# A change to a kernel

A Trainium2 kernel in raw Bass. Each change is traced through the code before it is run; then its result is given, and at the end why.

## The inputs

From the reference program:

~~~python
D_MODEL = 1024
BATCH = 1
SEQ = 1024
DEPTH = 1
N_ATTN_HEADS = 8
ATTN_HEAD_DIM = 64
N_KV_GROUPS = 2
Q_LORA_RANK = 256
N_IDX_HEADS = 8
IDX_HEAD_DIM = 64
TOPK_MAX = 256
Q_BLOCK = 128
N_BUCKETS = 32
MAX_DISTANCE = 128
N_REC_HEADS = 4
REC_HEAD_DIM = 128
CHUNK = 64
FFN_HIDDEN = -(-8 * D_MODEL // (3 * 256)) * 256
ATTN_WIDTH = N_ATTN_HEADS * ATTN_HEAD_DIM
KV_WIDTH = N_KV_GROUPS * ATTN_HEAD_DIM
IDX_Q_WIDTH = N_IDX_HEADS * IDX_HEAD_DIM
REC_WIDTH = N_REC_HEADS * REC_HEAD_DIM
IN_SPLITS = [Q_LORA_RANK, KV_WIDTH, KV_WIDTH, IDX_HEAD_DIM, N_IDX_HEADS,
             REC_WIDTH, REC_WIDTH, REC_WIDTH, REC_WIDTH, 2 * D_MODEL]
IN_WIDTH = sum(IN_SPLITS)
IN_POINTS = [int(p) for p in np.cumsum(IN_SPLITS)[:-1]]
EPS = 1e-6
kernel_name = "hybrid_dsa_hgrn2_gated_block"
_drawn_inputs = setup_inputs
def setup_inputs(seed: int = 0) -> dict:
    key = jax.random.key(seed)
    ks = jax.random.split(key, 20)
    f32 = jnp.float32
    def w(k, shape, fan_in):
        return jax.random.normal(k, shape, f32) * (fan_in ** -0.5)
    def gain(k, shape):
        return 1.0 + 0.02 * jax.random.normal(k, shape, f32)
    return {
        "x": jax.random.normal(ks[0], (BATCH, SEQ, D_MODEL), f32),
        "c": jax.random.normal(ks[1], (BATCH, D_MODEL), f32),
        "w_ada": w(ks[2], (DEPTH, D_MODEL, 6 * D_MODEL), D_MODEL),
        "b_ada": 0.02 * jax.random.normal(ks[3], (DEPTH, 6 * D_MODEL), f32),
        "norm1_w": gain(ks[4], (DEPTH, D_MODEL)),
        "w_in": w(ks[5], (DEPTH, D_MODEL, IN_WIDTH), D_MODEL),
        "q_norm_w": gain(ks[6], (DEPTH, Q_LORA_RANK)),
        "w_uq": w(ks[7], (DEPTH, Q_LORA_RANK, ATTN_WIDTH), Q_LORA_RANK),
        "w_uq_idx": w(ks[8], (DEPTH, Q_LORA_RANK, IDX_Q_WIDTH), Q_LORA_RANK),
        "rel_bias": 0.5 * jax.random.normal(ks[9], (N_BUCKETS, N_ATTN_HEADS), f32),
        "lb_logits": 0.5 * jax.random.normal(ks[10], (DEPTH + 1, REC_WIDTH), f32),
        "rec_norm_w": gain(ks[11], (DEPTH, REC_HEAD_DIM)),
        "w_branch_attn": w(ks[12], (DEPTH, ATTN_WIDTH, D_MODEL), ATTN_WIDTH),
        "w_branch_rec": w(ks[13], (DEPTH, REC_WIDTH, D_MODEL), REC_WIDTH),
        "w_out": w(ks[14], (DEPTH, D_MODEL, D_MODEL), D_MODEL),
        "norm2_w": gain(ks[15], (DEPTH, D_MODEL)),
        "w_ffn_gate": w(ks[16], (DEPTH, D_MODEL, FFN_HIDDEN), D_MODEL),
        "w_ffn_up": w(ks[17], (DEPTH, D_MODEL, FFN_HIDDEN), D_MODEL),
        "w_ffn_down": w(ks[18], (DEPTH, FFN_HIDDEN, D_MODEL), FFN_HIDDEN),
        "final_norm_w": gain(ks[19], (D_MODEL,)),
    }
def setup_inputs(seed=0):
    import zlib
    import numpy as np
    out = dict(_drawn_inputs(seed))
    spreads = {}
    factors = {'norm1_w': 5.87,
     'q_norm_w': 8.0,
     'lb_logits': 5.801,
     'rec_norm_w': 8.0,
     'norm2_w': 15.811,
     'final_norm_w': 7.777,
     'rel_bias': 6.254}
    for name, (base, spread) in spreads.items():
        noise = np.random.default_rng([zlib.crc32(name.encode()), seed]).standard_normal(out[name].shape)
        drawn = base * np.exp(spread * noise) if base else spread * noise
        out[name] = __import__('jax').numpy.asarray(drawn.astype(out[name].dtype))
    for name, factor in factors.items():
        out[name] = (out[name] * factor).astype(out[name].dtype)
    return out
~~~

## The kernel

This version passes the check below. Parts that the changes do not touch are left out, as marked.

~~~python
import math
from contextlib import ExitStack
import numpy as np
import concourse.bass as bass
from concourse import mybir
F32 = mybir.dt.float32
F32R = mybir.dt.float32r
I32 = mybir.dt.int32
U8 = mybir.dt.uint8
BF16 = mybir.dt.bfloat16
ALU = mybir.AluOpType
ACT = mybir.ActivationFunctionType
AX = mybir.AxisListType
P = 128
SEQ = 1024
D = 1024
KD = D // P
NT = SEQ // P
HALF = 512
NH = 8
HD = 64
# ... lines 22 to 28 left out
FF = 2816
KF = FF // P
# ... lines 31 to 38 left out
        self.order, self.src, self.dst, self.slot, self.full, self.free = [], {}, {}, {}, {}, {}
        self.fills, self.last = [0] * slots, [(None, None)] * slots
    def add(self, name, slot, src, dst, done, over=None):
        self.order.append(name)
        self.src[name], self.dst[name], self.slot[name] = src, dst, slot
        self.fills[slot] += len(dst) if isinstance(dst, list) else 1
        self.full[name] = 16 * self.fills[slot]
# ... lines 46 to 58 left out
def build(nc, ctx, T):
    def sb(name, shape, dt=F32):
        return ctx.enter_context(nc.sbuf_tensor(name, shape, dt))
    def sem(name):
        return ctx.enter_context(nc.semaphore(name))
    arena = sb("arena", [P, 47616])
    arena_base = nc.sbuf_base - 4 * 47616
    def rounded(name, off, *dims):
        return nc.alloc_sbuf_tensor_at(name, [P, *dims], F32R, offset=arena_base + 4 * off)
    def own(name, off, *dims):
        return nc.alloc_sbuf_tensor_at(name, [P, *dims], F32, offset=arena_base + 4 * off)[:]
    def at(off, *dims):
        n = 1
        for d in dims:
            n *= d
        ap = arena[:, off:off + n]
        if len(dims) == 2:
            ap = ap.rearrange("p (a b) -> p a b", a=dims[0])
        if len(dims) == 3:
            ap = ap.rearrange("p (a b c) -> p a b c", a=dims[0], b=dims[1])
        return ap
    A0, B0, C0, D0, E0, F0, G0, H0 = 0, 8192, 12288, 16384, 20480, 25088, 29184, 43520
# ... lines 81 to 93 left out
    cqT = at(G0 + 2048, 2, SEQ)
# ... lines 95 to 123 left out
    raw = own("raw", H0, 4, SEQ)
    w_hi = [rounded(f"w_hi{i}", o, SEQ) for i, o in enumerate((22528, 40960))]
    w_lo = [rounded(f"w_lo{i}", o + SEQ, SEQ) for i, o in enumerate((22528, 40960))]
    spill = [at(D0 + 2048 + HALF * i, HALF) for i in range(2)]
    spill_q = [at(G0 + 8192 + HALF * i, HALF) for i in range(2)]
    gate_in = [own(f"gate_in{i}", F0 + 2048 * i, 2, SEQ) for i in range(2)]
    y_tmp = own("y_tmp", G0 + 8192, 2, SEQ)
    mixT = own("mixT", B0, KD * SEQ)
    x1 = own("x1", A0, NT, D)
    mix_hi = [rounded(f"mix_hi{i}", D0 + 1024 * i, HALF) for i in range(2)]
# ... lines 134 to 151 stand in the diff
    c_act = sb("c_act", [P, KD])
    c_wide = sb("c_wide", [P, KD, P])
    mod = sb("mod", [P, 32])
    pick = sb("pick", [P, 1])
    gain1 = sb("gain1", [P, KD])
    gain2 = sb("gain2", [P, KD])
# ... lines 158 to 172 left out
    e_hi = [nc.alloc_sbuf_tensor_at(f"e_hi{i}", [P, SEQ], F32R, offset=o) for i, o in enumerate(early_at)]
    e_lo = [nc.alloc_sbuf_tensor_at(f"e_lo{i}", [P, SEQ], F32R, offset=o + 4 * SEQ) for i, o in enumerate(early_at)]
    brow = sb("brow", [NH, 384])
    rb_sb = sb("rb_sb", [NB, NH])
    bk_sb = at(E0 + 1024, 384)[0:NB, :]
# ... lines 178 to 183 stand in the diff
    far_max = sb("far_max", [P, 2])
    pp = [ctx.enter_context(nc.psum_tensor(f"pp{i}", [P, 1024], F32)) for i in range(4)]
    bank = [pp[i // 2][:, (i % 2) * 512:(i % 2) * 512 + 512] for i in range(8)]
    bias_d = nc.dram_tensor("bias_rows", [NH, 384], F32, kind="Internal").ap()
    x1_d = nc.dram_tensor("x1_rows", [SEQ, D], F32, kind="Internal").ap().rearrange("(t p) d -> t p d", p=P)
    q_d = nc.dram_tensor("queries_t", [4 * P, SEQ], F32, kind="Internal").ap()
# ... lines 190 to 195 stand in the diff
        return w[:, c0:c0 + n].rearrange("(k p) c -> p k c", p=P)
    w_in = T["w_in"][0]
# ... lines 198 to 216 left out
    pj_full = sem("pj_full")
# ... lines 218 to 262 left out
    qi_full = sem("qi_full")
# ... lines 264 to 297 left out
    raw_full = [sem(f"raw_full{i}") for i in range(4)]
    hi_ready = sem("hi_ready")
    lo_ready = sem("lo_ready")
    w_used = sem("w_used")
    st_hi = sem("st_hi")
    st_lo = sem("st_lo")
# ... lines 304 to 307 left out
    res_full = sem("res_full")
    res_gated = sem("res_gated")
    x1_ready = sem("x1_ready")
    x1_stored = [sem(f"x1_stored{i}") for i in range(2)]
    sq4_done = sem("sq4_done")
    xn2_ready = sem("xn2_ready")
    t2_full = sem("t2_full")
# ... lines 315 to 322 stand in the diff
    dn_gated = sem("dn_gated")
# ... lines 324 to 342 left out
    ADA_COLS = [0, D, HALF, D + HALF]
# ... lines 344 to 359 left out
    def plan_rows(name, cols):
        for q in range(4):
            rows = w_in[2 * q * P:2 * (q + 1) * P, :].rearrange("(k p) c -> p k c", p=P)
# ... lines 363 to 400 left out
        return ring_buf[:, s].rearrange("p k c -> p (k c)"), e_hi[e % 2][:, :], e_lo[e % 2][:, :]
# ... lines 402 to 408 stand in the diff
        return 32 * (n // 4 + 1) if n < KD else 16 * (KD // 4) + 16 * (n // 4 + 1)
    def split_hi(act, n, i=0, per=0):
        act.wait_ge(raw_full[n % 4], i * (4 * per) + raw_count(n))
        if n >= 2:
            act.wait_ge(w_used, i * per + (n - 1))
        act.activation(w_hi[n % 2][:, :], raw[:, n % 4, :], ACT.Copy).then_inc(hi_ready, 1)
    def split_lo(dve, n, i=0, per=0):
        dve.wait_ge(hi_ready, i * per + (n + 1))
        dve.tensor_tensor(w_lo[n % 2][:, :], raw[:, n % 4, :], w_hi[n % 2][:, :].bitcast(F32), ALU.subtract).then_inc(lo_ready, 1)
    def split_product(out, pairs, start=True, stop=True):
        for k, (ah, al, bh, bl) in enumerate(pairs):
            nc.tensor.matmul(out, ah, bh, start=start and k == 0, stop=False)
# ... lines 421 to 426 stand in the diff
    REC_TILES += [("gate", q, j) for q in (2, 3) for j in range(4)]
# ... lines 428 to 434 left out
    ORDER = list(reversed(range(NT)))
# ... lines 436 to 442 left out
    def _(sp):
        rows = [
# ... lines 445 to 459 left out
        def load(name):
            for signal, value in ring.free[name]:
                sp.wait_ge(signal, value)
            dst, src = ring.dst[name], ring.src[name]
# ... lines 464 to 468 left out
        def ada_columns(j):
            for q in range(4):
                src = w_ada[2 * q * P:2 * (q + 1) * P, ADA_COLS[j]:ADA_COLS[j] + HALF].rearrange("(k p) c -> p k c", p=P)
# ... lines 472 to 494 left out
        for i, part in enumerate((2, 5)):
# ... lines 496 to 540 left out
        def out_tile(i):
            n = S_WO + i
            raw_free(n)
            sp.dma_start(raw[:, n % 4, :], wo[:, i % KD, :]).then_inc(raw_full[n % 4], 16)
# ... lines 545 to 549 left out
        sp.wait_ge(w_used, KD)
        for t in range(NT):
            sp.dma_start(x1[:, t, :], x_d[t]).then_inc(x_loaded[t], 16)
        for i in range(4, 2 * KD):
            out_tile(i)
# ... lines 555 to 579 stand in the diff
        sp.dma_start(fin_row, T["final_norm_w"].rearrange("(o d) -> o d", o=1).broadcast_to([P, D])).then_inc(fin_loaded, 16)
        with sp.Fori(2, DN_LOOP) as i:
            down_steps(0, range(2, 6), i)
        down_steps(1, range(2))
        with sp.Fori(0, DN_LOOP) as i:
            down_steps(1, range(2, 6), i)
# ... lines 586 to 590 left out
    def _(pool):
# ... lines 592 to 680 left out
        for i, (b, h) in enumerate(ITEMS):
# ... lines 682 to 684 left out
            pool.tensor_tensor(near[i % 2][:, 0:n], bias8[:, h, 256 - n:256], W[b][:, P * (b + 1) - n:P * (b + 1)],
                               ALU.add).then_inc(near_ready, 1)
        for t in range(NT):
# ... lines 688 to 693 stand in the diff
            pool.tensor_tensor(x1b[:, t, :], x1b[:, t, :], res2_tmp[t % 2], ALU.add).then_inc(x2_ready, 1)
# ... lines 695 to 700 left out
    def _(act):
# ... lines 702 to 710 left out
        def split_to(last):
            while hi_done[0] <= last:
                e = hi_done[0]
                name = E_NAMES[e]
                raw_tile, hi, _ = split_views(name)
# ... lines 716 to 760 left out
        for hf in range(2):
# ... lines 762 to 766 left out
        for hf in range(2):
# ... lines 768 to 793 left out
        for hf in range(2):
# ... lines 795 to 894 left out
        for hf in range(2):
# ... lines 896 to 976 left out
        def stationary_hi(st, src):
            hi = mix_hi if st < ST_DN else hid_hi
            act.activation(hi[st % 2][:, :], src, ACT.Copy).then_inc(st_hi, 1)
        def square(t):
            act.wait_ge(x1_ready, t + 1)
            if t:
                act.wait_ge(sq4_done, t)
            act.activation(sq_tmp, x1[:, t, :], ACT.Square, accum_out=ss[:, t:t + 1]).then_inc(sq4_done, 1)
            act.dma_start(x1_d[t], x1[:, t, :]).then_inc(x1_stored[t // 4], 16)
        def root(hf):
            act.wait_ge(mean_ready, hf + 5)
            act.activation(rstd[:, 4 * hf:4 * hf + 4], ss[:, 8 + 4 * hf:12 + 4 * hf], ACT.Sqrt).then_inc(root_ready, 1)
        for i in range(2 * KD):
            th, k = divmod(i, KD)
            if i == 13:
                for t in range(4):
                    square(t)
            if i == 14:
                root(0)
# ... lines 996 to 1034 stand in the diff
                if t:
                    act.wait_ge(sq5_done, t)
# ... lines 1037 to 1042 stand in the diff
        down_steps(1, range(2))
        with act.Fori(0, 3) as i:
            down_steps(1, range(2, 6), i)
        final_sums(0)
        with act.Fori(3, DN_LOOP) as i:
            down_steps(1, range(2, 6), i)
        final_sums(1)
    @block.tensor
# ... lines 1051 to 1057 stand in the diff
        def turn4(dst, tiles):
            for c, a in enumerate(tiles):
                last = pe.transpose(dst[:, c * P:(c + 1) * P], a, ident[:, :])
            return last
# ... lines 1062 to 1094 left out
        def key_part(name, b0, ks):
            e = E[name]
            pe.wait_ge(e_lo_ready, e + 1)
            for k in ks:
                pe.wait_ge(hT_lo_first, k + 1)
                pe.wait_ge(hT_lo_second, k + 1)
                for hf in range(2):
                    cols = slice(hf * HALF, (hf + 1) * HALF)
# ... lines 1103 to 1116 left out
        def token_major(n, name, width):
            for q in range(4):
# ... lines 1119 to 1121 left out
                for t in range(NT):
                    cols = slice(t * P, (t + 1) * P)
# ... lines 1124 to 1132 left out
        def one_tile(name, g0):
            e = E[name]
            pe.wait_ge(e_lo_ready, e + 1)
            for hf in range(2):
# ... lines 1137 to 1143 left out
                cols = slice(hf * HALF, (hf + 1) * HALF)
                split_product(bank[g % 2], [(e_hi[e % 2][:, k * P:(k + 1) * P], e_lo[e % 2][:, k * P:(k + 1) * P],
                                             hT_hi[:, k, cols], hT_lo[:, k, cols]) for k in range(KD)]).then_inc(pj_full, 1)
        one_tile(("rf", 0), G_RF0)
        pe.wait_ge(cqn_ready, 1)
        for n in range(4):
            kk, hf = divmod(n, 2)
            turn4(bank[2 + n], [cq_tok[:, 4 * hf + t, kk * P:(kk + 1) * P] for t in range(4)]).then_inc(cqt_full, 1)
        use("uqi")
        w_qi = ring_uq[ring.slot["uqi"]]
        pe.wait_ge(cqt_free, 4)
        for m in range(4):
# ... lines 1156 to 1162 stand in the diff
        def query_half(x):
# ... lines 1164 to 1170 stand in the diff
                pe.wait_ge(pj_free, G_RF0 + 2)
            if p >= 2:
# ... lines 1173 to 1186 left out
        def half(x):
            name, hf = REC_TILES[x // 2], x % 2
            e, g = E[name], G_GATE[0] + x
            cols = slice(hf * HALF, (hf + 1) * HALF)
# ... lines 1191 to 1216 left out
        def rec_first(h):
# ... lines 1218 to 1224 left out
            for k in range(2):
                turn4(bank[2 + k], [zT[nz % 2][:, c * P:(c + 1) * P] for c in range(4 * k, 4 * k + 4)]).then_inc(kl_full, 1)
# ... lines 1227 to 1232 left out
        def rec_last(h):
            pe.wait_ge(lv_free, LV * h + LV)
            pe.wait_ge(state_ready, h + 1)
            for k in range(2):
                for c in range(4 * k, 4 * k + 4):
# ... lines 1238 to 1244 stand in the diff
        for i in range(16):
            last = pe.matmul(bank[2][:, i:i + 1], ada_acc[i // 8][:, i % 8 * P:(i % 8 + 1) * P], vrows[:, 0:1], start=True, stop=True)
# ... lines 1247 to 1312 left out
        def turn(i):
            b, h = ITEMS[i]
            pe.wait_ge(p_ready, i + 1)
            for k in range((b + 4) // 4):
# ... lines 1317 to 1324 left out
                turn4(out, [p_buf[i % 2][:, c * P:(c + 1) * P] for c in range(4 * k, min(4 * k + 4, b + 1))]).then_inc(pt_full, 1)
        def weigh(i):
# ... lines 1327 to 1329 left out
                pe.wait_ge(pt_free2, i + 1)
# ... lines 1331 to 1337 stand in the diff
            turn4(bank[b % 2], [attn_tok[:, m * P:(m + 1) * P] for m in range(4)]).then_inc(at_full, 1)
# ... lines 1339 to 1356 left out
        for m in range(KD):
            pe.wait_ge(lo_ready, m + 1)
            if m >= 2:
                pe.wait_ge(y_gated, m - 1)
            for r, (hi, lo) in enumerate(((attn_hi, attn_lo), (rec_hi, rec_lo))):
                for hf in range(2):
                    cols = slice(hf * HALF, (hf + 1) * HALF)
                    w = [slice((4 * r + k) * P, (4 * r + k + 1) * P) for k in range(4)]
# ... lines 1365 to 1378 stand in the diff
                    last.then_inc(full, 1)
        pe.wait_ge(y_gated, KD)
        for i in range(2 * KD):
# ... lines 1382 to 1428 stand in the diff
                down_steps(th, range(2, 6), i)
            down_steps(th, range(KF - 4, KF))
    @block.vector
    def _(dve):
# ... lines 1433 to 1763 left out
        def stationary_lo(st, src, i=0):
            hi, lo = (mix_hi, mix_lo) if st < ST_DN else (hid_hi, hid_lo)
            dve.wait_ge(st_hi, i * 4 + (st + 1))
            dve.tensor_tensor(lo[st % 2][:, :], src, hi[st % 2][:, :].bitcast(F32), ALU.subtract).then_inc(st_lo, 1)
# ... lines 1768 to 1777 left out
        def norm2(hf):
            dve.wait_ge(sq4_done, 4 * hf + 4)
            dve.tensor_scalar(ss[:, 8 + 4 * hf:12 + 4 * hf], ss[:, 4 * hf:4 * hf + 4], 1.0 / D, EPS, ALU.mult, ALU.add).then_inc(mean_ready, 1)
            dve.wait_ge(root_ready, hf + 5)
            link(dve.reciprocal(rstd[:, 8 + 4 * hf:12 + 4 * hf], rstd[:, 4 * hf:4 * hf + 4]))
            if hf == 0:
                dve.wait_ge(x1_stored[0], 16 * 4)
            for t in range(4 * hf, 4 * hf + 4):
                dve.tensor_scalar(xn2[t], x1[:, t, :], rstd[:, 8 + t:9 + t], None, ALU.mult).then_inc(xn2_ready, 1)
        for i in range(2 * KD):
            th, k = divmod(i, KD)
# ... lines 1789 to 1794 left out
            if i == KD + 1:
                gate_res(2)
# ... lines 1797 to 1846 stand in the diff
        def final_norm(hf):
            dve.wait_ge(sq5_done, 4 * hf + 4)
            dve.tensor_scalar(ss[:, 24 + 4 * hf:28 + 4 * hf], ss[:, 16 + 4 * hf:20 + 4 * hf], 1.0 / D, EPS, ALU.mult, ALU.add).then_inc(mean_ready, 1)
            dve.wait_ge(root_ready, hf + 7)
            link(dve.reciprocal(rstd[:, 24 + 4 * hf:28 + 4 * hf], rstd[:, 16 + 4 * hf:20 + 4 * hf]))
            for t in range(4 * hf, 4 * hf + 4):
                dve.scalar_tensor_tensor(x1b[:, t, :], x1b[:, t, :], rstd[:, 24 + t:25 + t], fin_row, ALU.mult, ALU.mult).then_inc(y_ready, 1)
# ... lines 1854 to 1903 left out
~~~

## The check

Each version is built for the chip and then run in the instruction-level simulator with its race detector on. The run must end, and the outputs must be finite and agree with the reference within bounds. A version can fail by a data race, a semaphore race, a deadlock, NaN or inf, wrong values, a read of memory that it has not written, or a refusal by the build. The simulator fills memory that was never written with NaN and refuses most reads of bytes that still belong to an earlier tile.

## Change 1, to the kernel above

~~~diff
--- before.py
+++ after.py
@@ -134,18 +134,27 @@
     mix_lo = [rounded(f"mix_lo{i}", D0 + 1024 * i + HALF, HALF) for i in range(2)]
     res_tmp = [own(f"res_tmp{i}", D0 + 2048 + 1024 * i, D) for i in range(2)]
     sq_tmp = own("sq_tmp", D0 + 4096, D)
-    h2_hi, h2_lo = rounded("h2_hi", 24576, KD, SEQ), rounded("h2_lo", 32768, KD, SEQ)
-    xn2 = [x1[:, t, :] for t in range(4)] + [own(f"xn2_{t}", B0 + D * t, D) for t in range(4)]
-    h2_tmp = [own(f"h2_tmp{i}", D0 + HALF * i, HALF) for i in range(2)]
-    hidT = own("hidT", A0, KF * SEQ)
+    COMBO = {2: 24576, 4: 28672, 1: 0, 3: 4096, 5: 8192, 7: 12288, 6: 16384}
+    cb_hi = {q: rounded(f"cb_hi{q}", o, 4, HALF) for q, o in COMBO.items()}
+    cb_lo = {q: rounded(f"cb_lo{q}", o + 2048, 4, HALF) for q, o in COMBO.items()}
+    cb_sum = {q: own(f"cb_sum{q}", o + 2048, 4, HALF) for q, o in COMBO.items()}
+    h2_part = [[own(f"h2_part{f}{t}", 32768 + 2048 * (f + 2 * t), 4, HALF) for t in range(2)] for f in range(2)]
+    xn2 = [x1[:, t, :] for t in range(4)] + [own(f"xn2_{t}", B0 + D * t, D) for t in range(4, NT)]
+    wp_at = [22528, 23552, 40960, 41984]
+    wp_hi = [rounded(f"wp_hi{i}", o, HALF) for i, o in enumerate(wp_at)]
+    wp_lo = [rounded(f"wp_lo{i}", o + HALF, HALF) for i, o in enumerate(wp_at)]
+    wp_sum = [own(f"wp_sum{i}", o + HALF, HALF) for i, o in enumerate(wp_at)]
+    stage = [own(f"stage{j}", 36864 + SEQ * j, SEQ) for j in range(2)]
+    hid_in = [own(f"hid_in{i}", 34816 + HALF * i, HALF) for i in range(4)]
     x1b = own("x1b", 24576, NT, D)
     hid_hi = [rounded(f"hid_hi{i}", 32768 + 1024 * i, HALF) for i in range(2)]
     hid_lo = [rounded(f"hid_lo{i}", 32768 + 1024 * i + HALF, HALF) for i in range(2)]
-    res2_tmp = [own(f"res2_tmp{i}", 34816 + 1024 * i, D) for i in range(2)]
+    res2_tmp = [own(f"res2_tmp{i}", 1024 * i, D) for i in range(2)]
     fin_row = own("fin_row", 36864, D)
     sq2_tmp = own("sq2_tmp", 37888, D)
     ring_buf = at(H0, 4, 8, P)
     ring_uq = [at(H0 + 1024 * i, 2, 512) for i in range(4)]
+    part_at = {(0, 2): at(22016, HALF), (0, 5): at(43008, HALF), (1, 5): at(20480, HALF), (1, 1): at(20992, HALF)}
     ident = sb("ident", [P, P])
     vrows = sb("vrows", [P, P])
     vcol = sb("vcol", [P, V_END])
@@ -178,6 +187,7 @@
     silu_buf = [bias8.rearrange("p h j -> p (h j)")[:, HALF * i:HALF * (i + 1)] for i in range(4)]
     g1_row = c_wide.rearrange("p k c -> p (k c)")
     g2_row = scan_gate[:, :]
+    part_at[(0, 1)], part_at[(1, 2)] = g1_row[:, 0:HALF], g1_row[:, HALF:D]
     nmax = sb("nmax", [P, 16])
     rsum = sb("rsum", [P, 16])
     rinv = sb("rinv", [P, 8])
@@ -190,6 +200,7 @@
     rg_d = nc.dram_tensor("rec_gate", [SEQ, RW], F32, kind="Internal").ap()
     g2_d = nc.dram_tensor("gate2_row", [1, D], F32, kind="Internal").ap()
     gates_d = nc.dram_tensor("gates_t", [2 * D, SEQ], F32, kind="Internal").ap()
+    hid_d = nc.dram_tensor("hidden_t", [FF, SEQ], F32, kind="Internal").ap()
     x_d = T["x"][0].rearrange("(t p) d -> t p d", p=P)
     out_d = T["out"][0].rearrange("(t p) d -> t p d", p=P)
     def wtile(w, c0, n=P):
@@ -315,8 +326,13 @@
     t2_read = sem("t2_read")
     h2_hi_ready = sem("h2_hi_ready")
     h2_ready = sem("h2_ready")
-    g_full = sem("g_full")
-    up_full = sem("up_full")
+    sum_ready = sem("sum_ready")
+    part_copied = sem("part_copied")
+    mixed = sem("mixed")
+    combined = sem("combined")
+    hid_stored = sem("hid_stored")
+    h2_sum_pool = sem("h2_sum_pool")
+    h2_sum_dve = sem("h2_sum_dve")
     silu_ready = sem("silu_ready")
     hid_ready = sem("hid_ready")
     dn_full = sem("dn_full")
@@ -402,7 +418,6 @@
     SCORED = list(range(TOPK // P, NT))
     S_WO = KD
     S_FF = S_WO + 2 * KD
-    S_DN = S_FF + 2 * KF
     ST_DN = 2 * KD
     DN_LOOP = (KF - 2) // 4
     def raw_count(n):
@@ -421,6 +436,50 @@
             nc.tensor.matmul(out, ah, bl, start=False, stop=False)
             last = nc.tensor.matmul(out, al, bh, start=False, stop=stop and k == len(pairs) - 1)
         return last
+    FF_PAIRS = KF // 2
+    FIRST = [(m, q) for q in (2, 4, 5, 1, 3, 7, 6) for m in range(2)]
+    LATER = [(m, q) for m in range(2) for q in (2, 5, 1, 4, 3, 7, 6)]
+    PER = len(FIRST)
+    S_DN = S_FF + PER * FF_PAIRS
+    PEELED, TURNS = 3, (FF_PAIRS - 3) // 2
+    WEIGHTS_OF = {1: ((0, 0), (1, 1), ALU.add), 2: ((1, 0), (1, 1), ALU.add), 3: ((0, 0),), 4: ((1, 1),), 5: ((0, 0), (0, 1), ALU.add),
+                  6: ((1, 0), (0, 0), ALU.subtract), 7: ((0, 1), (1, 1), ALU.subtract)}
+    INPUTS_OF = {1: ((0, 0), (1, 1), ALU.add), 2: ((0, 0),), 3: ((0, 1), (1, 1), ALU.subtract), 4: ((1, 0), (0, 0), ALU.subtract), 5: ((1, 1),),
+                 6: ((0, 0), (0, 1), ALU.add), 7: ((1, 0), (1, 1), ALU.add)}
+    BANK_OF = {2: 0, 5: 1, 1: 2, 4: 3, 3: 0, 7: 1, 6: 2}
+    COMBO_ORDER = [2, 4, 5, 1, 3, 7, 6]
+    COPIED = (2, 5, 1)
+    COPY_BEFORE = {3: 2, 7: 5, 6: 1}
+    STEPS_OF = {4: (0,), 3: (1,), 7: (2, 3), 6: (4, 5)}
+    def product(n):
+        p, x = divmod(n, PER)
+        m, q = (LATER if p else FIRST)[x]
+        return p, x, m, q
+    def rank(n, kinds):
+        p, x, _, _ = product(n)
+        order = LATER if p else FIRST
+        return p * 2 * len(kinds) + sum(q in kinds for _, q in order[:x + 1])
+    def copy_rank(p, m, q):
+        order = [a for a in (LATER if p else FIRST) if a[1] in COPIED]
+        return 6 * p + order.index((m, q)) + 1
+    def mix_rank(p, m, step):
+        return 4 * p + 2 * m + step
+    def steps_at(p, m, q):
+        if p == 0 and m:
+            return {7: (0, 1, 2, 3), 6: (4, 5)}.get(q, ())
+        return STEPS_OF.get(q, ())
+    def combine_rank(p, m, step):
+        order = [(a, b) for a, q in (LATER if p else FIRST) for b in steps_at(p, a, q)]
+        return 12 * p + order.index((m, step)) + 1
+    def out_part(m, s):
+        return stage[s // 2][:, s % 2 * HALF:(s % 2 + 1) * HALF] if m else silu_buf[s]
+    def ff_raw(p, i=0):
+        return i * 32 + (16 * (KD // 4) + 16 * (S_FF // 4 + p + 1))
+    def ff_weight(m, part):
+        r, c = part
+        return raw[:, 2 * m + r, c * HALF:(c + 1) * HALF]
+    def dn_raw(u, i=0):
+        return i * 32 + (ff_raw(FF_PAIRS - 1) + 32 * (u // 4 + 1))
     UNITS = 9
     LV = 9
     REC_TILES = [("gate", 0, j) for j in range(4)] + [("rf", 2), ("rq", 2)] + [("gate", 1, j) for j in range(4)] + [("rf", 3), ("rq", 3)]
@@ -555,25 +614,43 @@
         wg = T["w_ffn_gate"][0].rearrange("(k p) c -> p k c", p=P)
         wu = T["w_ffn_up"][0].rearrange("(k p) c -> p k c", p=P)
         wd = T["w_ffn_down"][0].rearrange("(f p) c -> p f c", p=P)
-        def ffn_tiles(i):
+        def ffn_tile(p, m, i=0):
             for j in range(2):
-                for m, w in enumerate((wg, wu)):
-                    n = S_FF + 2 * j + m
-                    sp.wait_ge(lo_ready, i * 4 + (n - 3))
-                    sp.dma_start(raw[:, n % 4, :].rearrange("p (k c) -> p k c", c=P), w[:, :, bass.ds(i * 256 + j * P, P)]).then_inc(raw_full[n % 4], 16)
-        ffn_tiles(0)
-        with sp.Fori(1, KF // 2) as i:
-            ffn_tiles(i)
+                sp.dma_start(raw[:, 2 * m + j, :].rearrange("p (k c) -> p k c", c=P),
+                             (wg, wu)[m][:, :, bass.ds(i * 512 + (p * 256 + j * P), P)]).then_inc(raw_full[2 * m + j], 16)
+        def store_hidden(p, i=0):
+            sp.wait_ge(hid_ready, i * 8 + (4 * p + 4))
+            for j in range(2):
+                sp.dma_start(hid_d[bass.ds(i * 512 + (p * 256 + j * P), P), :], stage[j]).then_inc(hid_stored, 16)
+        def pair_tiles(p, i=0):
+            for m in range(2):
+                sp.wait_ge(lo_ready, i * (2 * PER) + (S_FF + (PER * (p - 1) + 7 * (m + 1) if p > 1 else 13 + m)))
+                ffn_tile(p, m, i)
+            store_hidden(p - 1, i)
+        for m in range(2):
+            for j in range(2):
+                sp.wait_ge(lo_ready, S_FF + 2 * m + j - 3)
+            ffn_tile(0, m)
+        for p in range(1, PEELED):
+            pair_tiles(p)
+        with sp.Fori(0, TURNS) as i:
+            for p in range(PEELED, PEELED + 2):
+                pair_tiles(p, i)
         def down_steps(th, steps, i=0):
             for f in steps:
-                n = S_DN + th * KF + f
-                sp.wait_ge(lo_ready, i * 4 + (n - 3))
-                sp.dma_start(raw[:, n % 4, :].unsqueeze(1), wd[:, bass.ds(i * 4 + f, 1), :]).then_inc(raw_full[n % 4], 16)
-        down_steps(0, range(2))
-        with sp.Fori(0, 2) as i:
-            down_steps(0, range(2, 6), i)
+                u = th * KF + f
+                if u < 4:
+                    sp.wait_ge(lo_ready, S_DN - (7 if u < 2 else 0))
+                else:
+                    sp.wait_ge(st_lo, i * 4 + (ST_DN + u - 3))
+                sp.dma_start(raw[:, u % 4, :].unsqueeze(1), wd[:, bass.ds(i * 4 + f, 1), :]).then_inc(raw_full[u % 4], 16)
+                sp.dma_start(hid_in[u % 4], hid_d[bass.ds(i * 512 + f * P, P), th * HALF:(th + 1) * HALF]).then_inc(raw_full[u % 4], 16)
+        down_steps(0, range(4))
+        store_hidden(FF_PAIRS - 1)
+        down_steps(0, range(4, 10))
         for hf in range(2):
             sp.wait_ge(x1_stored[hf], 16 * 4)
+        sp.wait_ge(hid_stored, 32 * FF_PAIRS)
         sp.wait_ge(w_used, S_DN)
         for t in range(NT):
             sp.dma_start(x1b[:, t, :], x1_d[t]).then_inc(x_loaded[t], 16)
@@ -688,6 +765,53 @@
             pool.wait_ge(res_gated, t + 1)
             pool.wait_ge(x_loaded[t], 32)
             pool.tensor_tensor(x1[:, t, :], x1[:, t, :], res_tmp[t % 2], ALU.add).then_inc(x1_ready, 1)
+        def weight_sum(n, i=0):
+            p, x, m, q = product(n)
+            if len(WEIGHTS_OF[q]) < 3:
+                return
+            a, b, op = WEIGHTS_OF[q]
+            for r in range(2):
+                pool.wait_ge(raw_full[2 * m + r], ff_raw(p, i))
+            pool.wait_ge(w_used, i * (2 * PER) + (S_FF + n - 3 if n >= 4 else S_FF - 1))
+            pool.tensor_tensor(wp_sum[n % 4], ff_weight(m, a), ff_weight(m, b), op).then_inc(sum_ready, 1)
+        def mix_parts(p, m, i=0):
+            two, five, one = (part_at[(m, q)] for q in COPIED)
+            pool.wait_ge(part_copied, i * 12 + max(copy_rank(p, m, q) for q in COPIED))
+            if p:
+                pool.wait_ge(hid_stored if m else hid_ready, i * (64 if m else 8) + (32 if m else 4) * p)
+            pool.tensor_tensor(out_part(m, 0), one, five, ALU.subtract).then_inc(mixed, 1)
+            pool.tensor_tensor(out_part(m, 3), one, two, ALU.subtract).then_inc(mixed, 1)
+        def product_done(n, i=0):
+            p, x, m, q = product(n)
+            if x in ((3, 10) if p else (7, 10)):
+                if n == 10:
+                    pool.wait_ge(h2_sum_dve, 8)
+                mix_parts(p, int(x == 10), i)
+        def combo_sum(q, k):
+            a, b, op = INPUTS_OF[q]
+            pool.wait_ge(t2_read, 5 + k if q == 4 else 13 + k if q in (3, 6) else 9 + k)
+            if q == 3:
+                pool.wait_ge(x1_stored[1], 16 * 4)
+                pool.wait_ge(xn2_ready, NT)
+            if q in (6, 7):
+                pool.wait_ge(t2_read, 16)
+            pool.tensor_tensor(cb_sum[q][:, k, :], h2_part[a[0]][a[1]][:, k, :], h2_part[b[0]][b[1]][:, k, :], op).then_inc(h2_sum_pool, 1)
+        weight_sum(0)
+        weight_sum(1)
+        for k in range(4):
+            combo_sum(4, k)
+        for n in range(4, PEELED * PER):
+            product_done(n - 4)
+            weight_sum(n)
+            if n in (5, 7, 9, 11):
+                for k in range(2):
+                    combo_sum({5: 1, 7: 3, 9: 7, 11: 6}[n], k)
+        with pool.Fori(0, TURNS) as i:
+            for n in range(PEELED * PER, (PEELED + 2) * PER):
+                product_done(n - 4, i)
+                weight_sum(n, i)
+        for n in range(PER * FF_PAIRS - 4, PER * FF_PAIRS):
+            product_done(n)
         for t in range(NT):
             pool.wait_ge(dn_gated, t + 1)
             pool.wait_ge(x_loaded[t], 48)
@@ -996,39 +1120,74 @@
             split_hi(act, S_WO + i)
             act.wait_ge(mix_ready, k + 1)
             stationary_hi(i, mixT[:, k * SEQ + th * HALF:k * SEQ + (th + 1) * HALF])
-        split_hi(act, S_FF)
-        split_hi(act, S_FF + 1)
-        for g in range(2 * KD):
-            hf, k = divmod(g, KD)
-            if g == KD:
-                for t in range(4, NT):
-                    square(t)
-                root(1)
-            act.wait_ge(t2_read, g + 1)
-            act.activation(h2_hi[:, k, hf * HALF:(hf + 1) * HALF], h2_tmp[g % 2], ACT.Copy).then_inc(h2_hi_ready, 1)
-        def two_hidden(i):
-            for j in range(2):
-                for hf in range(2):
-                    if hf:
-                        act.wait_ge(w_used, i * 4 + (S_FF + 2 * j + 1))
-                    else:
-                        act.wait_ge(g_full, i * 2 + (j + 1))
-                    if not isinstance(i, int):
-                        act.wait_ge(hid_ready, i * 4 + (2 * j + hf - 3))
-                    act.activation(silu_buf[2 * j + hf], bank[4 * j + hf], ACT.Silu).then_inc(silu_ready, 1)
-                for m in range(2):
-                    split_hi(act, S_FF + 2 * j + m + 2, i, 4)
-        two_hidden(0)
-        with act.Fori(1, KF // 2) as i:
-            two_hidden(i)
+        def weight_hi(n, i=0):
+            p, x, m, q = product(n)
+            of = WEIGHTS_OF[q]
+            if len(of) == 3:
+                act.wait_ge(sum_ready, i * 20 + rank(n, (1, 2, 5, 6, 7)))
+                src = wp_sum[n % 4]
+            else:
+                act.wait_ge(raw_full[2 * m + of[0][0]], ff_raw(p, i))
+                act.wait_ge(w_used, i * (2 * PER) + (S_FF + n - 3 if n >= 4 else S_FF))
+                src = ff_weight(m, of[0])
+            act.activation(wp_hi[n % 4][:, :], src, ACT.Copy).then_inc(hi_ready, 1)
+        def silu(p, m_tile, t, i):
+            s = 2 * m_tile + t
+            act.wait_ge(combined, i * 24 + combine_rank(p, 0, {2: 0, 1: 1, 0: 3, 3: 5}[s]))
+            act.activation(silu_buf[s], silu_buf[s], ACT.Silu).then_inc(silu_ready, 1)
+        def product_done(n, i=0):
+            p, x, m, q = product(n)
+            act.wait_ge(w_used, i * (2 * PER) + (S_FF + n + 1))
+            if q in COPIED:
+                act.activation(part_at[(m, q)], bank[4 * m + BANK_OF[q]], ACT.Copy).then_inc(part_copied, 1)
+            if x == (6 if p else 12):
+                silu(p, 1, 0, i)
+                silu(p, 0, 1, i)
+                if p == 0:
+                    silu(p, 0, 0, i)
+            if x == 7 and p:
+                silu(p, 0, 0, i)
+            if x == (8 if p else 13):
+                silu(p, 1, 1, i)
+        def combo_hi(q, k):
+            a = INPUTS_OF[q]
+            if len(a) == 3:
+                src = cb_sum[q][:, k, :]
+                if q == 4 or k < 2:
+                    act.wait_ge(h2_sum_pool, k + 1 if q == 4 else 4 + 2 * [1, 3, 7, 6].index(q) + k + 1)
+                else:
+                    act.wait_ge(h2_sum_dve, 2 * [1, 3, 7, 6].index(q) + k - 1)
+            else:
+                src = h2_part[a[0][0]][a[0][1]][:, k, :]
+                act.wait_ge(t2_read, k + 1 if q == 2 else 9 + k)
+            act.activation(cb_hi[q][:, k, :], src, ACT.Copy).then_inc(h2_hi_ready, 1)
+        for n in range(4):
+            weight_hi(n)
+        for q in (2, 4):
+            for k in range(4):
+                combo_hi(q, k)
+        for t in range(4, NT):
+            square(t)
+        root(1)
+        for n in range(4, PEELED * PER):
+            product_done(n - 4)
+            weight_hi(n)
+            if n in (5, 7, 9, 11, 13):
+                for k in range(4):
+                    combo_hi({5: 5, 7: 1, 9: 3, 11: 7, 13: 6}[n], k)
+        with act.Fori(0, TURNS) as i:
+            for n in range(PEELED * PER, (PEELED + 2) * PER):
+                product_done(n - 4, i)
+                weight_hi(n, i)
+        def down_hi(u, i=0):
+            act.wait_ge(raw_full[u % 4], dn_raw(u, i))
+            act.wait_ge(w_used, i * 4 + (S_DN - 2 if u == 0 else S_DN + u - 1))
+            act.activation(w_hi[(u + 1) % 2][:, :], raw[:, u % 4, :], ACT.Copy).then_inc(hi_ready, 1)
         def down_steps(th, steps, i=0):
             for f in steps:
-                st = ST_DN + th * KF + f
-                if th or f >= 2:
-                    split_hi(act, S_DN + th * KF + f, i, 4)
-                else:
-                    act.wait_ge(hid_ready, 2 * KF)
-                stationary_hi(st, hidT[:, bass.ds(i * (4 * SEQ) + (f * SEQ + th * HALF), HALF)])
+                u = th * KF + f
+                down_hi(u, i)
+                stationary_hi(ST_DN + u, hid_in[u % 4])
         def final_sums(hf):
             for t in range(4 * hf, 4 * hf + 4):
                 act.wait_ge(x2_ready, t + 1)
@@ -1037,6 +1196,8 @@
                 act.activation(sq2_tmp, x1b[:, t, :], ACT.Square, accum_out=ss[:, 16 + t:17 + t]).then_inc(sq5_done, 1)
             act.wait_ge(mean_ready, hf + 7)
             act.activation(rstd[:, 16 + 4 * hf:20 + 4 * hf], ss[:, 24 + 4 * hf:28 + 4 * hf], ACT.Sqrt).then_inc(root_ready, 1)
+        for n in range(PER * FF_PAIRS - 4, PER * FF_PAIRS):
+            product_done(n)
         down_steps(0, range(2))
         with act.Fori(0, DN_LOOP) as i:
             down_steps(0, range(2, 6), i)
@@ -1051,7 +1212,7 @@
     def _(pe):
         def use(name):
             pe.wait_ge(ring_full[ring.slot[name]], ring.full[name])
-        def product(out, pairs):
+        def whole(out, pairs):
             for k, (a, b) in enumerate(pairs):
                 last = pe.matmul(out, a, b, start=(k == 0), stop=(k == len(pairs) - 1))
             return last
@@ -1156,7 +1317,7 @@
             for hf in range(2):
                 if m:
                     pe.wait_ge(qi_free, 2 * m + hf - 1)
-                product(bank[6 + hf], [(w_qi[:, k, m * P:(m + 1) * P], cqT[:, k, hf * HALF:(hf + 1) * HALF]) for k in range(2)]).then_inc(qi_full, 1)
+                whole(bank[6 + hf], [(w_qi[:, k, m * P:(m + 1) * P], cqT[:, k, hf * HALF:(hf + 1) * HALF]) for k in range(2)]).then_inc(qi_full, 1)
         pe.wait_ge(qi_free, 8)
         use("uq")
         w_q = ring_uq[ring.slot["uq"]]
@@ -1164,7 +1325,7 @@
             m, hf = divmod(x, 2)
             g = G_UQ + x
             pe.wait_ge(pj_free, g - 1)
-            product(bank[g % 2], [(w_q[:, k, m * P:(m + 1) * P], cqT[:, k, hf * HALF:(hf + 1) * HALF]) for k in range(2)]).then_inc(pj_full, 1)
+            whole(bank[g % 2], [(w_q[:, k, m * P:(m + 1) * P], cqT[:, k, hf * HALF:(hf + 1) * HALF]) for k in range(2)]).then_inc(pj_full, 1)
         for p, (b, hp) in enumerate([(b, hp) for b in SCORED for hp in range(NIH // 2)]):
             n = P * (b + 1)
             if p == 0:
@@ -1238,7 +1399,7 @@
                     pairs = [(pT_rec[:, c, :], ri_tok[:, c, h * P:(h + 1) * P])]
                     if c:
                         pairs.append((qaT[:, c * P:(c + 1) * P], states[:, c, :]))
-                    last = product(bank[2 + k][:, (c % 4) * P:(c % 4 + 1) * P], pairs)
+                    last = whole(bank[2 + k][:, (c % 4) * P:(c % 4 + 1) * P], pairs)
                 last.then_inc(ro_full, 1)
         pe.wait_ge(sc_relu, len(SCORED) * NIH)
         pe.wait_ge(ada_summed, len(LATE_STEPS) + 2)
@@ -1331,7 +1492,7 @@
             turn_of = i // NH
             if h == 0 and turn_of >= 2:
                 pe.wait_ge(attn_lo_ready, turn_of - 1)
-            product(bank[turn_of % 2][:, h * HD:(h + 1) * HD],
+            whole(bank[turn_of % 2][:, h * HD:(h + 1) * HD],
                     [(pT[i % 4][:, c, :], v_tok[:, c, (h // 4) * HD:(h // 4 + 1) * HD]) for c in range(b + 1)]).then_inc(pv_full, 1)
         def attn_out(b):
             pe.wait_ge(o_read, b + 1)
@@ -1365,14 +1526,14 @@
                     last = split_product(bank[4 * (m % 2) + 2 * r + hf],
                                          [(w_hi[m % 2][:, w[k]], w_lo[m % 2][:, w[k]], hi[:, k, cols], lo[:, k, cols]) for k in range(4)])
                 last.then_inc(w_used if r else y_full, 1)
-        def rows(n, ah, al, full, start=False, stop=False, gated=None):
+        def rows(w, ah, al, full, start=False, stop=False, gated=None):
             for t in range(4):
                 a = slice(t * P, (t + 1) * P)
                 if gated:
                     pe.wait_ge(gated[0], gated[1] + t)
                 for dh in range(2):
                     cols = slice(dh * HALF, (dh + 1) * HALF)
-                    last = split_product(bank[2 * t + dh], [(ah[:, a], al[:, a], w_hi[n % 2][:, cols], w_lo[n % 2][:, cols])], start, stop)
+                    last = split_product(bank[2 * t + dh], [(ah[:, a], al[:, a], w_hi[w][:, cols], w_lo[w][:, cols])], start, stop)
                 if t == 3:
                     last.then_inc(w_used, 1)
                 elif stop:
@@ -1382,47 +1543,42 @@
             th, k = divmod(i, KD)
             pe.wait_ge(lo_ready, S_WO + i + 1)
             pe.wait_ge(st_lo, i + 1)
-            rows(S_WO + i, mix_hi[i % 2], mix_lo[i % 2], res_full, k == 0, k == KD - 1, (res_gated, 1) if i == KD else None)
+            rows((S_WO + i) % 2, mix_hi[i % 2], mix_lo[i % 2], res_full, k == 0, k == KD - 1, (res_gated, 1) if i == KD else None)
         def turn_xn2(hf):
             pe.wait_ge(xn2_ready, 4 * hf + 4)
-            for k in range(KD):
-                g = hf * KD + k
+            for x in range(KD):
+                g, k = hf * KD + x, (x + 4 * hf) % KD
                 if g >= 4:
                     pe.wait_ge(t2_read, g - 3)
-                turn4(bank[4 + g % 4], [xn2[4 * hf + t][:, k * P:(k + 1) * P] for t in range(4)]).then_inc(t2_full, 1)
-        def hidden(j, m, hf, i=0):
-            n = S_FF + 2 * j + m
-            if hf == 0:
-                pe.wait_ge(lo_ready, i * 4 + (n + 1))
-            if not isinstance(i, int):
-                pe.wait_ge(hid_ready, i * 4 + (2 * j + hf - 3))
-            last = split_product(bank[4 * j + 2 * m + hf],
-                                 [(w_hi[n % 2][:, k * P:(k + 1) * P], w_lo[n % 2][:, k * P:(k + 1) * P],
-                                   h2_hi[:, k, hf * HALF:(hf + 1) * HALF], h2_lo[:, k, hf * HALF:(hf + 1) * HALF]) for k in range(KD)])
-            last.then_inc(w_used if hf else (up_full if m else g_full), 1)
+                turn4(bank[(1, 2, 5, 6)[g % 4]], [xn2[4 * hf + t][:, k * P:(k + 1) * P] for t in range(4)]).then_inc(t2_full, 1)
+        def strassen(n, i=0):
+            p, x, m, q = product(n)
+            pe.wait_ge(lo_ready, i * (2 * PER) + (S_FF + n + 1))
+            if p == 0:
+                pe.wait_ge(h2_ready, 4 * (COMBO_ORDER.index(q) + 1))
+            if q in COPY_BEFORE:
+                pe.wait_ge(part_copied, i * 12 + copy_rank(p, m, COPY_BEFORE[q]))
+            elif p:
+                pe.wait_ge(combined, i * 24 + combine_rank(p - 1, m, 5))
+            split_product(bank[4 * m + BANK_OF[q]], [(wp_hi[n % 4][:, k * P:(k + 1) * P], wp_lo[n % 4][:, k * P:(k + 1) * P],
+                                                      cb_hi[q][:, k, :], cb_lo[q][:, k, :]) for k in range(4)]).then_inc(w_used, 1)
         pe.wait_ge(res_gated, NT)
         turn_xn2(0)
-        pe.wait_ge(h2_ready, KD)
-        for m in range(2):
-            hidden(0, m, 0)
+        for n in range(4):
+            strassen(n)
         turn_xn2(1)
-        pe.wait_ge(h2_ready, 2 * KD)
-        for m in range(2):
-            hidden(0, m, 1)
-        for m in range(2):
-            for hf in range(2):
-                hidden(1, m, hf)
-        with pe.Fori(1, KF // 2) as i:
-            for j in range(2):
-                for m in range(2):
-                    for hf in range(2):
-                        hidden(j, m, hf, i)
+        pe.wait_ge(t2_read, 2 * KD)
+        for n in range(4, PEELED * PER):
+            strassen(n)
+        with pe.Fori(0, TURNS) as i:
+            for n in range(PEELED * PER, (PEELED + 2) * PER):
+                strassen(n, i)
         def down_steps(th, steps, i=0):
             for f in steps:
                 n, st = S_DN + th * KF + f, ST_DN + th * KF + f
                 pe.wait_ge(lo_ready, i * 4 + (n + 1))
                 pe.wait_ge(st_lo, i * 4 + (st + 1))
-                rows(n, hid_hi[st % 2], hid_lo[st % 2], dn_full, f == 0, f == KF - 1, (dn_gated, 1) if th and f == 0 else None)
+                rows((n + 1) % 2, hid_hi[st % 2], hid_lo[st % 2], dn_full, f == 0, f == KF - 1, (dn_gated, 1) if th and f == 0 else None)
         for th in range(2):
             down_steps(th, range(2))
             with pe.Fori(0, DN_LOOP - 1) as i:
@@ -1797,50 +1953,98 @@
                 gate_res(3)
             if i == 13:
                 norm2(0)
-        split_lo(dve, S_FF)
         for t in range(4, NT):
             gate_res(t)
-        split_lo(dve, S_FF + 1)
         def h2_read(g):
-            k = g % KD
+            hf, x = divmod(g, KD)
+            k = (x + 4 * hf) % KD
             dve.wait_ge(t2_full, g + 1)
-            if g >= 2:
-                dve.wait_ge(h2_ready, g - 1)
-            dve.tensor_scalar(h2_tmp[g % 2], bank[4 + g % 4], gain2[:, k:k + 1], mod[:, 16 + k:17 + k], ALU.mult, ALU.add).then_inc(t2_read, 1)
-        def h2_rest(g):
-            hf, k = divmod(g, KD)
-            cols = slice(hf * HALF, (hf + 1) * HALF)
-            dve.wait_ge(h2_hi_ready, g + 1)
-            dve.tensor_tensor(h2_lo[:, k, cols], h2_tmp[g % 2], h2_hi[:, k, cols].bitcast(F32), ALU.subtract).then_inc(h2_ready, 1)
-        for hf in range(2):
-            if hf:
-                norm2(1)
-            for k in range(KD):
-                h2_read(hf * KD + k)
-                if k:
-                    h2_rest(hf * KD + k - 1)
-            h2_rest(hf * KD + KD - 1)
-        dve.wait_ge(x1_stored[1], 16 * 4)
-        def two_hidden(i):
-            for j in range(2):
-                split_lo(dve, S_FF + 2 * j + 2, i, 4)
-                for hf in range(2):
-                    dve.wait_ge(silu_ready, i * 4 + (2 * j + hf + 1))
-                    if hf:
-                        dve.wait_ge(w_used, i * 4 + (S_FF + 2 * j + 2))
-                    else:
-                        dve.wait_ge(up_full, i * 2 + (j + 1))
-                    dve.tensor_tensor(hidT[:, bass.ds(i * (2 * SEQ) + (j * SEQ + hf * HALF), HALF)], bank[4 * j + 2 + hf], silu_buf[2 * j + hf],
-                                      ALU.mult).then_inc(hid_ready, 1)
-                split_lo(dve, S_FF + 2 * j + 3, i, 4)
-        two_hidden(0)
-        with dve.Fori(1, KF // 2) as i:
-            two_hidden(i)
+            dve.tensor_scalar(h2_part[k // 4][hf][:, k % 4, :], bank[(1, 2, 5, 6)[g % 4]], gain2[:, k:k + 1], mod[:, 16 + k:17 + k], ALU.mult,
+                              ALU.add).then_inc(t2_read, 1)
+        def weight_lo(n, i=0):
+            p, x, m, q = product(n)
+            of = WEIGHTS_OF[q]
+            src = wp_sum[n % 4] if len(of) == 3 else ff_weight(m, of[0])
+            dve.wait_ge(hi_ready, i * (2 * PER) + (S_FF + n + 1))
+            dve.tensor_tensor(wp_lo[n % 4][:, :], src, wp_hi[n % 4][:, :].bitcast(F32), ALU.subtract).then_inc(lo_ready, 1)
+        def combo_sum(q, k):
+            a, b, op = INPUTS_OF[q]
+            dve.wait_ge(t2_read, 16)
+            if q == 3:
+                dve.wait_ge(x1_stored[1], 16 * 4)
+                dve.wait_ge(xn2_ready, NT)
+            dve.tensor_tensor(cb_sum[q][:, k, :], h2_part[a[0]][a[1]][:, k, :], h2_part[b[0]][b[1]][:, k, :], op).then_inc(h2_sum_dve, 1)
+        def combo_lo(q, k):
+            a = INPUTS_OF[q]
+            src = cb_sum[q][:, k, :] if len(a) == 3 else h2_part[a[0][0]][a[0][1]][:, k, :]
+            dve.wait_ge(h2_hi_ready, 4 * COMBO_ORDER.index(q) + k + 1)
+            dve.tensor_tensor(cb_lo[q][:, k, :], src, cb_hi[q][:, k, :].bitcast(F32), ALU.subtract).then_inc(h2_ready, 1)
+        def combine(p, m, step, i):
+            s = (2, 1, 0, 0, 3, 3)[step]
+            out = out_part(m, s)
+            if step == 0 and p:
+                dve.wait_ge(hid_stored if m else hid_ready, i * (64 if m else 8) + (32 if m else 4) * p)
+            if step < 2:
+                dve.wait_ge(part_copied, i * 12 + copy_rank(p, m, 5 if step else 2))
+                other = part_at[(m, 5 if step else 2)]
+            else:
+                if step in (2, 4):
+                    dve.wait_ge(mixed, i * 8 + mix_rank(p, m, step // 2))
+                else:
+                    dve.wait_ge(combined, i * 24 + (combine_rank(p, m, step) - 1))
+                other = out
+            dve.tensor_tensor(out, bank[4 * m + (3, 0, 1, 3, 2, 0)[step]], other, ALU.add).then_inc(combined, 1)
+        def gate_hidden(p, i):
+            for x, s in enumerate((2, 1, 0, 3)):
+                dve.wait_ge(silu_ready, i * 8 + (4 * p + x + 1))
+                dve.wait_ge(combined, i * 24 + combine_rank(p, 1, (0, 1, 3, 5)[x]))
+                dve.tensor_tensor(out_part(1, s), out_part(1, s), silu_buf[s], ALU.mult).then_inc(hid_ready, 1)
+        def product_done(n, i=0):
+            p, x, m, q = product(n)
+            if not steps_at(p, m, q):
+                return
+            dve.wait_ge(w_used, i * (2 * PER) + (S_FF + n + 1))
+            if p == 0 and m and q == 7:
+                dve.wait_ge(h2_sum_pool, 12)
+                dve.wait_ge(h2_sum_dve, 8)
+            for step in steps_at(p, m, q):
+                combine(p, m, step, i)
+            if q == 6 and m:
+                gate_hidden(p, i)
+        for n in range(4):
+            weight_lo(n)
+        for x in range(KD):
+            h2_read(x)
+            if x:
+                combo_lo(2 if x <= 4 else 4, (x - 1) % 4)
+        combo_lo(4, 3)
+        norm2(1)
+        for n in range(4, PEELED * PER):
+            product_done(n - 4)
+            weight_lo(n)
+            if n == 5:
+                for x in range(KD):
+                    h2_read(KD + x)
+                    if x >= 4:
+                        combo_lo(5, x - 4)
+            if n in (7, 9, 11, 13):
+                q = {7: 1, 9: 3, 11: 7, 13: 6}[n]
+                for k in range(2, 4):
+                    combo_sum(q, k)
+                for k in range(4):
+                    combo_lo(q, k)
+        with dve.Fori(0, TURNS) as i:
+            for n in range(PEELED * PER, (PEELED + 2) * PER):
+                product_done(n - 4, i)
+                weight_lo(n, i)
+        for n in range(PER * FF_PAIRS - 4, PER * FF_PAIRS):
+            product_done(n)
         def down_steps(th, steps, i=0):
             for f in steps:
-                if th or f >= 2:
-                    split_lo(dve, S_DN + th * KF + f, i, 4)
-                stationary_lo(ST_DN + th * KF + f, hidT[:, bass.ds(i * (4 * SEQ) + (f * SEQ + th * HALF), HALF)], i)
+                u = th * KF + f
+                dve.wait_ge(hi_ready, i * 4 + (S_DN + u + 1))
+                dve.tensor_tensor(w_lo[(u + 1) % 2][:, :], raw[:, u % 4, :], w_hi[(u + 1) % 2][:, :].bitcast(F32), ALU.subtract).then_inc(lo_ready, 1)
+                stationary_lo(ST_DN + u, hid_in[u % 4], i)
         dve.wait_ge(gb_loaded, 48)
         def gate_down(t):
             gate_rows(t, dn_full, S_DN + KF * (t // 4 + 1), res2_tmp, g2_row, dn_gated, x2_ready)
~~~

### Trace

1. Hunks in order.
- Layout: COMBO tiles `cb_hi/cb_lo/cb_sum`, `h2_part` at 32768..40960, four `wp` slots, `stage` at 36864, `hid_in` at 34816..36864, `xn2` upper half at 12288, `res2_tmp` at 0, `part_at`.
- `hid_d` in DRAM, new semaphores, and Strassen tables and rank functions.
- SP: pair loads, hidden stores, and down loads of weight plus hidden row.
- Pool: weight sums, `mix_parts`, combo sums.
- Act: `weight_hi`, copies, silu, `combo_hi`, `down_hi`.
- PE: `product` renamed `whole`, transposes on banks 1,2,5,6, `strassen`, `rows` by slot.
- DVE: `h2_read`, lows, combines, gate, down lows.

2. Algebra. Is each output tile right? s=2 takes bank 3 (M4) plus part 2. s=1 takes bank 0 (M3) plus part 5. s=0 takes M1-M5, then bank 1 (M7) and bank 3 (M4). s=3 takes M1-M2, then bank 2 (M6) and bank 0 (M3). `WEIGHTS_OF` and `INPUTS_OF` give the matching seven products. The values are right.

3. Start values. S_FF=24, PER=14, FF_PAIRS=11, S_DN=178, TURNS=4. `ff_raw(0)`=32+16*7=144, equal to the old `raw_count(24)`. The wp slots 0,1 lie on `w_hi[0]/w_lo[0]`, last used by tile 22; Pool waits `w_used` 23. Slots 2,3 lie on tile 23's buffers; Act waits 24. These agree.

4. Do combo tiles land on live data? cb1 (0..4096) covers xn2[0..3]; `t2_read` 9 follows all eight first transposes. cb3 (4096..8192) covers x1 tiles 4..7; `x1_stored[1]` and `xn2_ready` 8 guard it. cb7 covers xn2[4..7]; `t2_read` 16 guards it. cb6 covers the mix and res buffers, already spent. `h2_sum_pool` ends at 4+8=12 and `h2_sum_dve` at 8, as the waits expect.

5. Stage against `h2_part[0][1]`: combos 3 and 6 read it. Pool's first stage write, at `product_done(10)`, waits `h2_sum_dve` 8. DVE's, at product 11, waits `h2_sum_pool` 12. Pool reaches that at n=14 and DVE supplies 8 at n=13, without a cycle.

6. PSUM: products 0..3 use banks 0,4,3,7, disjoint from the transposes. Product 4 (bank 1) comes after `pe.wait_ge(t2_read, 2 * KD)`. M3, M7 and M6 wait for the copies of M2, M5 and M1. For p>=1 the first writes wait `combine_rank(p - 1, m, 5)`, which follows every bank read of that m. The same wait protects `part_at`, because step 4 waited on `mixed`.

7. Could the pair loop deadlock? SP for p=1 waits `lo_ready` 37 and 38, loads both tiles, then `store_hidden(0)` waits `hid_ready` 4. DVE reaches it at n=17 with tile 0 of p=1 already loaded. Combine (1, m=1) needs `hid_stored` 32, which that store gives. A middle trip i=1 adds 28 products, 24 combines, 12 copies, 8 hiddens and 64 store counts. The last trip, i=3 with p=4, reads columns 2560..2815. No cycle appears.

8. Down phase start. u=0,1 wait `lo_ready` 171 and u=2,3 wait 178. Does `hid_d` rows 0..511 have an ordering? Before low 171 DVE had waited `hid_stored` 288 for pair 9, so pairs 0..8 have landed. Act's `down_hi(0)` writes `w_hi[1]` after `w_used` 176, when wp slots 2,3 (products 150,151) are done. These hold.

9. SP down reuse. `down_steps(0, range(4, 10))` waits `st_lo` at ST_DN+u-3. For u=9 that is ST_DN+6, so units 0..5 have been consumed.

10. The printed tail then runs `with sp.Fori(2, DN_LOOP) as i: down_steps(0, range(2, 6), i)`. Here `u = th * KF + f` omits i, so f=2 gives u=2 and f=3 gives u=3. The test `if u < 4` is a Python test made once, so both take `sp.wait_ge(lo_ready, S_DN - ...)`, i.e. 178. That was met long ago.

11. First trip, i=2, f=2: the real unit is 10, and it writes `raw[:, 2, :]` and `hid_in[2]`, which hold unit 6. Safe reuse needs `st_lo` ST_DN+7; SP has seen only ST_DN+6. Does a line between close it? The intervening waits are `x1_stored`, `hid_stored` 352 and `w_used` 178; none follows unit 6. The x1b and fin_row transfers are only issued, not waited for by SP. Nothing closes it.

12. f=3 likewise overwrites slot 3 (unit 7) unguarded. f=4 waits 8+ST_DN+1, protecting unit 8 correctly. Trips i=3 and i=4 have the same hole: at i=3 the preceding f=5 wait shows only units 0..9 consumed, while unit 14 overwrites unit 10. For th=1, u>=22 and the right branch is taken.

13. The DMAs of units 6 and 10 both add to `raw_full[2]` with no SP wait on it. The Trainium skill's DMA page says that transfers sharing a semaphore in flight can fill each other's count, and that a queue orders no completions. Act's wait for unit 6 is therefore exposed too. That is a second symptom of the same missing wait.

14. Weighing: arithmetic, layout and pair-loop waits close. The missing `st_lo` wait is certain in the code: DMA writes to raw and `hid_in` are unordered with the reads by Act and DVE, and with the earlier fill. A data race is forecast, with a semaphore race on `raw_full[2]` as the alternative report. Wrong values would need the detector to miss both.

Verdict before the run: it fails with a data race (chance of passing: 5 in 100).

### Result

The version failed with a data race.

~~~text
RaceCondition: Single-core race (core 0)
WRITE(raw_56) without proper synchronization with prior op READ(raw_56) which is DVE instruction #1381, but this WRITE is only synchronized with DVE instructions through #1380. The current op is SDMA packets on HWDGE queue of SP (qSPDynamicHW) engines 0,1,2,3,4,5,6,7,8,9,10,11,12,13,14,15 (#270 on engine 0).
Prior Instruction I-12741 : DVE TensorTensor wait:S[hi_ready]>=R[DVE_tmp_12738] out=[dt.float32r@w_lo1_60_set:[[1024, 128], [1, 1024]]] in=[dt.float32@raw_56_set+2048:[[4096, 128], [1, 1024]], dt.float32@w_hi1_58_set:[[1024, 128], [1, 1024]]] op=AluOpType.subtract  update:S[lo_ready]++1
Current Instruction I-578 :  SP DMACopy out=[dt.float32@raw_56_set+2048:[[4096, 128], [1, 1024]], R64[SP_bcreg0_lo:SP_bcreg0_hi]] in=[dt.float32@in_w_ffn_down_set:R[SP_tmp_576][[1024, 128], [1, 1024]], R64[SP_bcreg0_lo:SP_bcreg0_hi]] queue=qSPDynamicHW mode=Copy oob_is_err=True cce_op=AluOpType.bypass single_packet=False ant_dge_precooked=True  update:S[raw_full2]+=16
~~~

## Trying a fix

Steps 10 and 11 found this. `raw_56_set+2048` is `raw[:, 2, :]`: SP's looped load of unit 10, counted by `raw_full2`, meets DVE #1381, the weight subtraction of unit 6. SP is ordered only through #1380, which fits unit 5's `st_lo`.

~~~diff
--- before.py
+++ after.py
@@ -640,5 +640,5 @@
             for f in steps:
                 u = th * KF + f
-                if u < 4:
+                if u < 4 and isinstance(i, int):
                     sp.wait_ge(lo_ready, S_DN - (7 if u < 2 else 0))
                 else:
~~~

Inside the loop `i` is no int, so f=2 and f=3 take the `st_lo` branch. At i=2, f=2 waits for `ST_DN + 7`, which unit 6 gives; every later trip adds four. That also keeps each slot's `raw_full` fills apart. Units 0 to 3 keep their old waits. No deadlock follows, since unit u needs only unit u-4. The risk is a fault in the tail that never ran, such as `fin_row` or `res2_tmp`, whose guards appear sufficient. Chance of passing: 88 in 100.

The patched version passed the check.

The run confirms that the added test cures the fault: the loop's loads at f=2 and f=3 now wait for `st_lo` as those at f=4 and f=5 did, and the check reports no race in the tail that had not run before. The order added is only what reuse of a slot needs; no load waits for a later unit than u-4, and the change is kept whole. No other printed place needs mending. The patched version was not run on a chip.

## Why change 1 failed

A slot of `raw` or `hid_in` may be refilled only after a semaphore proves its last reader done. The rule comes from the code and the message. Before the change, SP's `down_steps` had no branch: every load waited for `lo_ready` at `i * 4 + (n - 3)`, so the bound moved with the trip.

A chip could be harmed too: no wait in the code of change 1 orders the DMA after the readers of the slot, so weights or hidden rows can be replaced before use (not run).

The trace in hindsight. The forecast was right. Steps 10 and 11 decided it, and both hold: the Python test on `u` without i, and SP's knowledge stopping at `st_lo` ST_DN+6. Recounted: S_DN=178, `ff_raw(0)`=144, `lo_ready` 171, `hid_stored` 288, and loop trips 2, 3 and 4. Step 13's second symptom, fills of units 6 and 10 in flight together on `raw_full[2]`, is gone in the patched version: `st_lo` ST_DN+7 implies that Act's wait for unit 6 has passed. The patched version's pass in the simulator agrees with the closings in steps 2 to 8.

To carry over. When a loop body picks its wait with a Python test on an unrolled index, evaluate that test for calls inside a runtime loop, where the index lacks the trip term, and check that the emitted wait proves the refilled slot's last read.
